# A change to a kernel

A Trainium2 kernel in raw Bass. Each change is traced through the code before it is run; then its result is given, and at the end why.

## The inputs

From the reference program:

~~~python
D_MODEL = 1024
BATCH = 1
SEQ = 256
DEPTH = 1
N_HEADS_A = 8
HEAD_DIM = 64
WIDTH_A = N_HEADS_A * HEAD_DIM
IDX_HEADS = 8
IDX_DIM = 64
TOPK_MAX = 256
N_HEADS_B = 8
WIDTH_B = N_HEADS_B * HEAD_DIM
N_BUCKETS = 32
MAX_DISTANCE = 128
PEER_HEADS = 8
N_KEYS = 128
N_EXPERTS = N_KEYS * N_KEYS
PEER_QDIM = 256
PEER_HALF = PEER_QDIM // 2
PEER_TOPK = 16
Q_BLOCK = 128
TOK_CHUNK = 128
EPS = 1e-6
IN_SPLIT_SIZES = (WIDTH_A, WIDTH_A, WIDTH_A,
                  IDX_HEADS * IDX_DIM, IDX_DIM, IDX_HEADS,
                  WIDTH_B, WIDTH_B, WIDTH_B,
                  D_MODEL, D_MODEL)
IN_WIDTH = 3 * WIDTH_A + IDX_HEADS * IDX_DIM + IDX_DIM + IDX_HEADS + 3 * WIDTH_B + 2 * D_MODEL
N_META = 16
NORM_EPS = 1e-6
SSM_WIDTH = D_MODEL // 2
SSM_GROUP = 16
SSM_GROUPS = SSM_WIDTH // SSM_GROUP
SSM_STATE = 64
ML_WIDTH = D_MODEL
ML_HEADS = 4
ML_HEAD_DIM = ML_WIDTH // ML_HEADS
ML_CHUNK = 64
ML_CONV = 4
ML_QKV_BLOCK = 4
PEER_NKEYS = 128
PEER_HALF_2 = PEER_QDIM // 2
def setup_inputs(seed=0):
    out = dict(first_inputs(seed))
    for name, value in second_inputs(seed + 1).items():
        if name != "x":
            out[name + "_2"] = value
    return out
def setup_inputs(seed=0):
    import zlib
    import numpy as np
    out = dict(_drawn_inputs(seed))
    spreads = {}
    factors = {'b_ada': 3.443,
     'norm1_g': 2.896,
     'norm2_g': 2.737,
     'ssm_a_re_2': 64.0,
     'ssm_a_im_2': 39.536,
     'ssm_log_dt_2': 43.128,
     'ssm_b_re_2': 52.456,
     'ssm_b_im_2': 51.352,
     'ssm_c_re_2': 52.552,
     'ssm_c_im_2': 50.632,
     'ssm_w_glu_2': 11.217,
     'ssm_b_glu_2': 191.916,
     'ml_conv_b_2': 3.104,
     'ml_norm_g_2': 4.787,
     'norm2_g_2': 5.036,
     'final_norm_g_2': 21.984,
     'ml_skip_2': 3.291}
    for name, (base, spread) in spreads.items():
        noise = np.random.default_rng([zlib.crc32(name.encode()), seed]).standard_normal(out[name].shape)
        drawn = base * np.exp(spread * noise) if base else spread * noise
        out[name] = __import__('jax').numpy.asarray(drawn.astype(out[name].dtype))
    for name, factor in factors.items():
        out[name] = (out[name] * factor).astype(out[name].dtype)
    return out
~~~

## The kernel

This version passes the check below. Parts that the changes do not touch are left out, as marked.

~~~python
import math
from contextlib import ExitStack
import numpy as np
import concourse.bass as bass
from concourse import mybir
F32 = mybir.dt.float32
I32 = mybir.dt.int32
U32 = mybir.dt.uint32
ALU = mybir.AluOpType
ACT = mybir.ActivationFunctionType
AX = mybir.AxisListType
P = 128
D = 1024
KD = D // P
# ... lines 15 to 26 left out
NKEYS = 128
EPS = 1e-6
S5G, S5C, S5N = 32, 16, 64
# ... lines 30 to 35 left out
GATHERED = 96
SHARED, SETS = 4, 2
FRONT = GATHERED + SHARED
SPREAD_END = GATHERED + SHARED * SETS
DENSE = TOK - SPREAD_END
PLACE_FROM = 42
SHARED_TOKENS_AFTER = (4, 8)
GATES_FROM = 52
# ... lines 44 to 50 stand in the diff
ADA_SLOTS = 8
# ... lines 52 to 59 left out
BUFFERS = 4
# ... lines 61 to 130 left out
        self.sem, self.base = sem, CREDIT
    def at(self, n):
        return n + self.base
    def advance(self, n):
        self.base += n
# ... lines 136 to 143 left out
    def then(self, ins):
        self(ins)
        self.wait()
class K:
    pass
def load(k, sp, n):
    what, at, unit, size = LOADS[n]
# ... lines 151 to 158 left out
def refill(k, sp, n, used, counts, after=None):
# ... lines 160 to 267 left out
def opening_inputs(k, vecs, row, rel, pt):
    nc, args = k.nc, k.args
    by_act, by_dve, squared, totalled = k.act_emptied, k.dve_emptied, k.sq_ready, k.extra_tile
    evac = copy_to(k, pt)
    with ExitStack() as ctx:
# ... lines 273 to 275 left out
        with nc.Block() as block:
# ... lines 277 to 375 left out
            def _(dve):
# ... lines 377 to 387 left out
                def scale(c):
                    nc.vector.tensor_tensor(sq[:, c, :], x[:, c, :], rs[:, 0, :], ALU.mult).then_inc(k.scaled.sem, 1)
                dve.wait_ge(k.x_dma, 16)
                for n in range(2):
                    part = slice(4 * n, 4 * n + 4)
# ... lines 393 to 415 left out
    for sig in (by_act, by_dve):
        sig.advance(NIN1 // 2)
    for sig in (k.scaled, k.weights_ready):
        sig.advance(KD)
    for sig in (k.act_step, k.rooted, k.inverted, k.probs_ready, k.qk_ready, totalled):
# ... lines 421 to 490 left out
def block1_attention(k, pt, v, kit, wi, bias0, bias1, yt):
# ... lines 492 to 496 left out
    with ExitStack() as ctx:
        sb = lambda n, s: ctx.enter_context(nc.sbuf_tensor(n, s, F32))
# ... lines 499 to 509 left out
        qk, mid, prob, flipped, copied, valued, done = (k.qk_ready, k.weights_ready, k.probs_ready, k.trans_ready,
# ... lines 511 to 726 left out
    for sig in (qk, mid, prob, flipped, copied, valued, done):
        sig.advance(n_items)
    for sig in (logit, idx):
        sig.advance(n_idx)
    for sig in (idx_relu, idx_used):
        sig.advance(2 * n_idx)
    for sig in (k.extra_tile, k.extra_out):
        sig.advance(EXTRA)
    k.at += EXTRA // 2
def merge1(k, pt, yt, merged):
    nc = k.nc
    with ExitStack() as ctx:
        part = ctx.enter_context(nc.sbuf_tensor("part", [P, 4, TOK], F32))
# ... lines 740 to 790 left out
def project_and_square(k, src, gate, sq, root, held=None, late=False):
    nc = k.nc
    added, squared, made = k.dve_emptied, k.sq_ready, k.tile_ready
    first_late = ADA_IN1 + LATE_MERGE
    with nc.Block() as block:
# ... lines 796 to 817 left out
        def _(dve):
            if held is not None:
                gain, inverse = held
# ... lines 821 to 825 left out
            for i in range(KD):
                x, ps = k.x[:, i, META:], k.bank[i % 7][:, 0:TOK]
                dve.wait_ge(made.sem, made.at(i + 1))
                if gate is None:
                    nc.vector.tensor_tensor(x, ps, x, ALU.add).then_inc(added.sem, 1)
                else:
                    nc.vector.scalar_tensor_tensor(x, ps, gate[:, i:i + 1], x, ALU.mult, ALU.add).then_inc(added.sem, 1)
# ... lines 833 to 844 left out
        def _(act):
            nc.scalar.activation(k.eps[:, 1:2], k.eps[:, 0:1], ACT.Sqrt)
            for i in range(KD):
# ... lines 848 to 851 left out
                act.wait_ge(added.sem, added.at(i + 1))
                nc.scalar.activation(sq[:, i, :], k.x[:, i, META:], ACT.Square).then_inc(squared.sem, 1)
            act.wait_ge(k.probs_ready.sem, k.probs_ready.at(1))
            nc.scalar.activation(root, k.bank[7][:, 0:TOK], ACT.Sqrt, bias=k.eps[:, 0:1], scale=1.0 / D)
    k.at += KD // 2
# ... lines 857 to 863 stand in the diff
    NP, NS = GATHERED, SPREAD_END
    S = P // SHARED
    NB = NKEYS
# ... lines 867 to 870 left out
    GROUP, BUF = 4, 4
    NGROUPS = DENSE // GROUP
    after = [GATES_FROM + g * (LAST_GATES - GATES_FROM) // (NGROUPS - 1) for g in range(NGROUPS)]
# ... lines 874 to 883 stand in the diff
        work = sb("work", [P, 4096])
        rows = sb("expert_rows", [P, BUFFERS, 2 * D])
        picked = sb("picked", [P, 3, P])
        index = sb("expert_index", [P, TT, P], I32)
        best_i = sb("best_index", [P, LISTS, PK], U32)
        pos = sb("top_pos", [P, HALF, PK], U32)
        whole = sb("picked_int", [P, P], I32)
        htok = sb("h_tokens", [P, D])
        tmp = sb("expert_act", [P, 3, DENSE])
# ... lines 893 to 897 left out
        placed = sb("shared_pairs", [P, 2, SHARED * SETS])
# ... lines 899 to 941 left out
        pick = picked[:, :, :].rearrange("p a t -> p (a t)")
        root1, root2 = pick[:, 0:TOK], tmp[:, :, :].rearrange("p a t -> p (a t)")[:, 0:TALL]
        msq = pick[:, TOK:].rearrange("p (k t) -> p k t", t=META)
        inv1, inv2, inv12 = k.choice[:, 2, :], htok[:, 0:TALL], htok[:, TALL:TALL + TOK]
        both = htok[:, TALL + TOK:TALL + TOK + KD]
        g1, g2 = k.vec("final_g"), k.vec("norm1_g_2")
# ... lines 948 to 953 stand in the diff
                def load_ahead(c):
                    if c < AHEAD:
                        sp.dma_start(ahead_tile(c), k.args["ut" + layer][AHEAD_UPS[c], :, :]).then_inc(k.ahead_loaded[c], 16)
                sp.dma_start(rows[:, BUFFERS - 1, :], k.args["dense"][DENSE_AT["keys" + layer], :, :]).then_inc(k.keys_dma, 16)
# ... lines 958 to 961 left out
                if last:
                    for c in range(0, KD, 2):
                        sp.wait_ge(k.recip_ready.sem, k.recip_ready.at(c + 2))
                        sp.dma_start(out[:, c:c + 2, :], k.h[:, c:c + 2, 0:TOK]).then_inc(k.out_dma, 16)
                    sp.wait_ge(k.out_dma, 16 * KD // 2)
            @block.gpsimd
# ... lines 968 to 974 stand in the diff
                        pool.wait_ge(k.listed.sem, k.listed.at(2))
# ... lines 976 to 982 stand in the diff
            @block.tensor
            def _(pe):
# ... lines 985 to 996 left out
                def score(m):
                    tt, q = m // 4, m % 4
                    if m == 0:
                        pe.wait_ge(k.keys_dma, 16 * int(layer))
# ... lines 1001 to 1011 left out
                def up(e):
                    if e in AHEAD_UPS:
                        i = AHEAD_UPS.index(e)
                        pe.wait_ge(k.ahead_loaded[i], 16 * int(layer))
# ... lines 1016 to 1151 left out
            def _(act):
# ... lines 1153 to 1156 left out
                def geld(e):
# ... lines 1158 to 1165 left out
                def weigh_hots(g):
                    act.wait_ge(k.hots.sem, k.hots.at(g + 1))
                    for q in range(GROUP):
                        t = SPREAD_END + g * GROUP + q
                        ins = nc.scalar.activation(first[:, g % BUF, q, :], first[:, g % BUF, q, :], ACT.Copy,
                                                   scale=k.choice[:, 2, t:t + 1])
# ... lines 1172 to 1240 left out
                def widen(m):
                    tokens = slice(GATHERED + SHARED * m, GATHERED + SHARED * (m + 1))
                    nc.scalar.activation(wide.rearrange("p (k a b) -> p k a b", k=KD, a=SHARED),
                                         k.h[:, :, tokens].unsqueeze(3).broadcast_to([P, KD, SHARED, S]), ACT.Copy)\
                        .then_inc(k.widened.sem, 1)
                def shared_tokens(m):
                    for n in range(2):
                        act.wait_ge(k.flipped.sem, k.flipped.at(2 * m + n + 5))
                        nc.scalar.activation(htok_shared[m][:, n * 512:(n + 1) * 512], k.bank[2 * m + n][:, :], ACT.Copy)\
# ... lines 1250 to 1256 stand in the diff
                    if p == late + 5:
# ... lines 1258 to 1267 left out
                for n in range(2):
                    act.wait_ge(k.joined.sem, k.joined.at(4 * n + 4))
# ... lines 1270 to 1275 left out
                act.wait_ge(k.totalled.sem, k.totalled.at(1))
# ... lines 1277 to 1282 left out
                for i in range(KD):
                    act.wait_ge(k.joined.sem, k.joined.at(KD + i + 1))
# ... lines 1285 to 1289 left out
                act.wait_ge(k.totalled.sem, k.totalled.at(2 if last else 3))
# ... lines 1291 to 1295 left out
            def _(dve):
                ch = Chain(dve, k.dve_step)
                def turn(n):
                    ch(nc.vector.tensor_copy(extra[(n - 1) * Q:n * Q, :], acc[X, :]))
                    ch.wait()
                    if n < 3:
                        ch(nc.vector.memset(acc[X, :], 0.0))
                        ch(nc.vector.tensor_copy(htok[X, :], htok[n * Q:(n + 1) * Q, :]))
                        ch.wait()
                def dot(p):
                    u = rows[:, p % BUFFERS, 0:D]
                    dve.wait_ge(k.row_dma[p % BUFFERS], 16 * (k.rows_taken + p // BUFFERS + 1))
                    nc.vector.tensor_tensor_reduce(u, u, htok[:, :] if p < NP else htok_shared[(p - NP) // SHARED], 1.0, 0.0, ALU.mult, ALU.add,
                                                   dots[:, p:p + 1]).then_inc(k.dotted.sem, 1)
                def add(p):
                    dve.wait_ge(k.paired.sem, k.paired.at(p + 1))
                    if p:
                        dve.wait_ge(k.added.sem, k.added.at(p))
                    v, total = rows[:, p % BUFFERS, D:], acc[:, :] if p < NP else acc_shared[(p - NP) // SHARED]
                    if p in (NP, NP + SHARED):
                        ins = nc.vector.tensor_scalar(total, v, pcoef[:, p:p + 1], None, ALU.mult)
                    else:
# ... lines 1318 to 1329 stand in the diff
                            nc.vector.tensor_tensor(acc[T, :], acc[T, :], extra[T, :], ALU.add).then_inc(k.summed.sem, 1)
# ... lines 1331 to 1350 left out
                def select(tt, half):
# ... lines 1352 to 1404 left out
                    if half:
                        if tt:
                            dve.wait_ge(k.copied.sem, k.copied.at(3))
                            shared = k.choice[:, :, GATHERED:SPREAD_END]
                            nc.vector.scalar_tensor_tensor(shared[:, 1, :], shared[:, 0, :], float(NKEYS), shared[:, 1, :],
                                                           ALU.mult, ALU.add).then_inc(k.coded.sem, 1)
# ... lines 1411 to 1433 left out
                def one_hots(g):
                    dve.wait_ge(k.gated.sem, k.gated.at(g - BUF + 1))
                    dve.wait_ge(k.copied.sem, k.copied.at(3 if SPREAD_END + (g + 1) * GROUP <= P else 4))
# ... lines 1437 to 1441 left out
                def multiply(g):
                    e = after[g] + 1
                    a = A[:, 0:e, g * GROUP:(g + 1) * GROUP]
# ... lines 1445 to 1456 stand in the diff
                    for kk in range(KD):
                        nc.vector.scalar_tensor_tensor(k.h[:, kk, half], k.x[:, kk, META + tt * P:META + (tt + 1) * P],
                                                       gain[:, kk:kk + 1], inverse[:, half], ALU.mult, ALU.mult)\
# ... lines 1460 to 1473 left out
                for e in range(GATES_FROM, NB + 2):
                    for g in groups_after(e + 2):
# ... lines 1476 to 1490 stand in the diff
                    if gate is None:
# ... lines 1492 to 1494 left out
                    ins.then_inc(k.joined.sem, 1)
                def scale_out(cols, n, lead):
                    dve.wait_ge(k.rooted.sem, k.rooted.at(n if last else 2 * n - 1))
                    ch.then(nc.vector.reciprocal(inv1[:, cols], root1[:, cols]))
                    if last:
                        for kk in range(KD):
                            ins = nc.vector.scalar_tensor_tensor(k.h[:, kk, cols], real(kk, cols), gain_out[:, kk:kk + 1],
                                                                 inv1[:, cols], ALU.mult, ALU.mult)
                            if n == 2:
                                ins.then_inc(k.recip_ready.sem, 1)
                        return
                    dve.wait_ge(k.totalled.sem, k.totalled.at(2 * n))
# ... lines 1507 to 1513 left out
                    for kk in range(KD):
                        nc.vector.scalar_tensor_tensor(k.h[:, kk, META + cols.start:META + cols.stop], real(kk, cols),
                                                       both[:, kk:kk + 1], inv12[:, cols], ALU.mult, ALU.mult)
                        if lead:
                            ins = nc.vector.scalar_tensor_tensor(k.h[:, kk, 0:META], meta[:, kk, :], g2[:, kk:kk + 1],
                                                                 inv2[:, 0:META], ALU.mult, ALU.mult)
                            if kk == KD - 1:
                                ins.then_inc(k.front_scaled.sem, 1)
# ... lines 1522 to 1531 left out
                for i in range(KD):
# ... lines 1533 to 1538 left out
                    if not last and i:
                        dve.wait_ge(k.joined.sem, k.joined.at(KD + i))
                        nc.vector.tensor_tensor(sq[:, i - 1, back], real(i - 1, back), real(i - 1, back), ALU.mult)\
                            .then_inc(k.dense_squared.sem, 1)
                if not last:
                    dve.wait_ge(k.joined.sem, k.joined.at(2 * KD))
                    nc.vector.tensor_tensor(sq[:, KD - 1, back], real(KD - 1, back), real(KD - 1, back), ALU.mult)\
                        .then_inc(k.dense_squared.sem, 1)
# ... lines 1547 to 1549 left out
    for sig in {scaled, normed}:
# ... lines 1551 to 1555 left out
    for sig in (k.shifted, k.exped, k.chosen):
        sig.advance(TT)
    for sig in (k.hots, k.spread, k.gated, k.evicted, k.multiplied):
        sig.advance(NGROUPS)
    for sig in (k.pre, k.geld, k.w_used):
        sig.advance(NB)
    k.weighed.advance(len(mixed))
    for sig in (k.dotted, k.carried, k.paired, k.added):
        sig.advance(NS)
    k.widened.advance(SETS)
    for sig in (k.summed, k.pool_step, k.coded, k.placed):
# ... lines 1567 to 1573 left out
    if last:
        k.recip_ready.advance(KD)
# ... lines 1576 to 1587 stand in the diff
    HG = S5G // 2
    with ExitStack() as ctx:
        pw = ctx.enter_context(nc.sbuf_tensor(k.name("s5_pw"), [P, 4, S5G], F32))
        t2 = mixed[:, :, :].rearrange("p a n -> p (a n)").rearrange("p (g m) -> p g m", g=HG)
        with nc.Block() as block:
# ... lines 1593 to 1596 left out
            def _(pe):
                for j in range(NTILES):
# ... lines 1599 to 1611 left out
                        ins = nc.tensor.matmul(out, left, right, start=kk == 0, stop=kk == KD - 1)
# ... lines 1613 to 1620 stand in the diff
                        nc.scalar.activation(ux[:, j, :], k.bank[(j + EARLY_BANK) % BANKS][:, 0:TALL], ACT.Copy).then_inc(k.act_emptied.sem, 1)
# ... lines 1622 to 1624 left out
                    if j == 20:
                        act.wait_ge(k.qk_ready.sem, k.qk_ready.at(1))
                        b = s5_input_blocks(s5)
                        for r in range(2):
                            own, opposite = k.const[:, C_GRP][:, r:r + 1], s5.opposite[:, r:r + 1]
# ... lines 1630 to 1643 stand in the diff
                ch.then(pool.memset(cgrp[:, :, :, :], 0.0))
                pool.wait_ge(k.qk_ready.sem, k.qk_ready.at(1))
                for n in range(2):
                    for r in range(2):
                        nc.gpsimd.tensor_copy(cgrp[:, n, :, 48 * r:48 * r + S5C],
                                              cfold[:, n, :, :].rearrange("p (i r) c -> p i r c", r=2)[:, :, r, :])
# ... lines 1650 to 1701 stand in the diff
                ch.then(nc.vector.tensor_tensor(cfold[:, 0, :, :], cfold[:, 0, :, :], cfold[:, 1, :, :], ALU.subtract))
                ch.then(nc.vector.tensor_tensor(cfold[:, 1, :, :], cr, fi, ALU.mult))
                ch.then(nc.vector.tensor_tensor(cr, ci, fr, ALU.mult))
# ... lines 1705 to 1734 left out
                    n *= 2
# ... lines 1736 to 1743 stand in the diff
    return s5.bgrp[:, :, :, :].rearrange("p a j m -> p (a j m)").rearrange("p (r n c m) -> p r n c m", r=2, n=2, c=4)
def s5_branch(k, ux, mixed, zg, s5):
    nc = k.nc
    rad, rot, cgrp, z, tin = s5.rad, s5.rot, s5.cgrp, s5.z, s5.tin
# ... lines 1748 to 1756 left out
    result, gate = k.bank[6], k.bank[7][:, 0:TOK]
# ... lines 1758 to 1859 left out
    for sig in (bu, bused, scanned):
# ... lines 1861 to 1865 left out
    for sig in (k.extra_tile, k.extra_out):
# ... lines 1867 to 1871 left out
    at = [0]
# ... lines 1873 to 1889 left out
    ml.late = (spare[:, 0:TOK], spare[:, TOK:2 * TOK - P + META])
    ml.den = spare[:, 512:512 + 2 * MH * TT].rearrange("p (a h t) -> p a h t", a=2, h=MH)
    ml.root = spare[:, 544:544 + 3 * MH * TT].rearrange("p (a h t) -> p a h t", a=3, h=MH)
    after = ml.bd.rearrange("p m n -> p (m n)")
# ... lines 1894 to 1898 left out
    ml.weigh, low = [], 0
# ... lines 1900 to 2086 left out
    for sig in (rowed, flipped):
        sig.advance(2)
    for sig in (k.sq_ready, k.recip_ready, k.act_step):
# ... lines 2090 to 2103 left out
def mlstm_heads(k, zg, ml):
    nc = k.nc
    scored, masked, decayed, weighed, summed, used, valued = (k.qk_ready, k.recip_ready, k.act_emptied, k.weights_ready,
# ... lines 2107 to 2110 left out
    qkv, vn, sel, rows, wcol, floor, weigh, late, skipped, ht = (ml.qkv, ml.vn, ml.sel, ml.rows, ml.wcol, ml.floor, ml.weigh,
# ... lines 2112 to 2117 left out
    with nc.Block() as block:
# ... lines 2119 to 2123 left out
        def _(pe):
# ... lines 2125 to 2143 left out
            def turn(h):
                pe.wait_ge(scaled.sem, scaled.at(2 * h + 2))
                for o in range(2):
                    for tt in range(TT):
                        ins = nc.tensor.transpose(k.bank[(2, 3, 0, 1)[h]][:, o * TOK + tt * P:o * TOK + (tt + 1) * P],
                                                  hz[:, h, tt, o * P:(o + 1) * P], k.const[:, C_ID])
                ins.then_inc(turned.sem, 1)
# ... lines 2151 to 2169 left out
        def _(act):
            def scale(h):
# ... lines 2172 to 2193 left out
        def _(dve):
# ... lines 2195 to 2208 left out
            def gate(h):
# ... lines 2210 to 2220 left out
            def invert(h):
                dve.wait_ge(rooted.sem, rooted.at(h + 1))
                nc.vector.reciprocal(root[:, 2, h, :], root[:, 1, h, :]).then_inc(inverted.sem, 1)
# ... lines 2224 to 2241 left out
    for sig in (summed, used, valued, turned, rooted, inverted):
        sig.advance(MH)
    for sig in (masked, decayed, weighed):
        sig.advance(3 * MH)
    for sig in (gated, squared, scaled):
        sig.advance(2 * MH)
    k.pool_step.advance(1)
SIGNALS = ("w_used", "tile_ready", "act_emptied", "dve_emptied", "dve_step", "act_step", "pool_step", "sq_ready",
# ... lines 2250 to 2256 stand in the diff
    def name(n):
# ... lines 2258 to 2260 left out
    with ExitStack() as ctx:
        sb = lambda n, s, d=F32: ctx.enter_context(nc.sbuf_tensor(n, s, d))
        k.counters = {n: Signal(ctx.enter_context(nc.semaphore(n))) for n in SIGNALS + PEER_SIGNALS}
        (k.w_used, k.tile_ready, k.act_emptied, k.dve_emptied, k.dve_step, k.act_step, k.pool_step, k.sq_ready,
         k.recip_ready, k.qk_ready, k.weights_ready, k.probs_ready, k.trans_ready, k.ada_done, k.bias_rows, k.extra_tile, k.extra_out, k.squared, k.rooted, k.inverted,
         k.scaled, k.turned) = (k.counters[n] for n in SIGNALS)
# ... lines 2267 to 2273 stand in the diff
        k.ada_more = [ctx.enter_context(nc.semaphore(f"ada_more{i}")) for i in range(ADA_SLOTS)]
        k.ahead_loaded = [ctx.enter_context(nc.semaphore(f"ahead_loaded{i}")) for i in range(AHEAD)]
        k.row_dma = [ctx.enter_context(nc.semaphore(f"row_dma{i}")) for i in range(BUFFERS)]
        k.keys_dma, k.cond_dma, k.rel_dma, k.vec_dma, k.const_dma, k.x_dma, k.bias_dma, k.s5_dma, k.ml_dma, k.out_dma = (
            ctx.enter_context(nc.semaphore(n)) for n in ("keys_dma", "cond_dma", "rel_dma", "vec_dma", "const_dma", "x_dma", "bias_dma", "s5_dma", "ml_dma", "out_dma"))
        k.bank = [ctx.enter_context(nc.psum_tensor(f"bank{i}", [P, 512], F32)) for i in range(BANKS)]
        k.bias_dram = nc.dram_tensor("bias_rows", (P, HEADS, 3 * P), F32, kind="Internal").ap()
        k.ring = sb("ring", [P, HALVES, D])
        k.x = sb("x", [P, KD, TALL])
# ... lines 2283 to 2290 left out
        k.mod = sb("mod", [P, 6 * KD])
        k.gain = sb("gain", [P, 2, KD])
        k.choice = sb("choice", [P, 3, TOK])
        def done(what):
            return stop == what
        def finish(src):
            with nc.Block() as block:
                @block.sync
                def _(sp):
                    sp.dma_start(out, src).then_inc(k.out_dma, 16)
                    sp.wait_ge(k.out_dma, 16)
# ... lines 2302 to 2308 left out
        with ExitStack() as ctx1:
            sb1 = lambda n, s: ctx1.enter_context(nc.sbuf_tensor(n, s, F32))
# ... lines 2311 to 2327 left out
            if done("att"):
                return finish(yt[:, :, :])
            merge1(k, pt, yt, merged)
# ... lines 2331 to 2337 stand in the diff
            return finish(k.h[:, :, META:])
        with ExitStack() as ctx1:
            sb1 = lambda n, s: ctx1.enter_context(nc.sbuf_tensor(n, s, F32))
            zg = sb1("z_gates", [P, 24, TOK])
            mixed = sb1("mixed", [P, KD, TOK])
# ... lines 2343 to 2355 stand in the diff
                    s5.bm = sb3("s5_b", [P, 4, 2 * S5N])
                    s5.opposite = sb3("s5_opposite", [P, 2])
                    s5.z = sb3("s5_z", [P, 2, TALL])
# ... lines 2359 to 2390 left out
def layout(a):
# ... lines 2392 to 2402 left out
    part = lambda i: w[:, o[i]:o[i + 1]]
# ... lines 2404 to 2407 left out
    for at, i in ((0, 4), (64, 4), (128, 5)):
# ... lines 2409 to 2460 left out
def kernel(**inputs):
# ... lines 2462 to 2465 left out
    args = {n: nc.dram_tensor(f"in_{n}", x.shape, F32, kind="ExternalInput").ap() for n, x in arrays.items()}
# ... lines 2467 to 2470 left out
~~~

## The check

Each version is built for the chip and then run in the instruction-level simulator with its race detector on. The run must end, and the outputs must be finite and agree with the reference within bounds. A version can fail by a data race, a semaphore race, a deadlock, NaN or inf, wrong values, a read of memory that it has not written, or a refusal by the build. The simulator fills memory that was never written with NaN and refuses most reads of bytes that still belong to an earlier tile. The race detector takes semaphore waits and drains, with what follows from them, as order. Queue order serves between TensorE's matmuls and transposes, except in the row-tile case below; on another engine it does not order a compute instruction's write after an earlier compute instruction's read, whatever the distance. It also counts as data races, when nothing orders them, two engines on one PSUM bank and 32-partition quadrant, reads included; two matmuls from different row tiles of one tiling mode into one bank and quadrant; and two Pool instructions in which different Q7 cores both read or both write the same 16 partitions, the cores being counted from each operand's start partition. A wait on an engine's compute instruction covers its earlier compute instructions. Most reads of SBUF or PSUM bytes last written under another tensor's name are refused, padding included.

## Change 1, to the kernel above

~~~diff
--- before.py
+++ after.py
@@ -44,7 +44,7 @@
 LAST_GATES = 125
 EARLY_TILES, EARLY_BANK = 4, 2
 EARLY_PAIRS, IN_SELECT = 24, 20
-PAIR_AT = (3, 5, 7, 9, 11, 13, 15, 17, 19, 22, 24, 26, 28, 30, 32, 34, 36, 38, 40, 42, 45, 46, 48, 50)
+PAIR_AT = (3, 5, 7, 9, 11, 13, 15, 17, 19, 22, 24, 26, 28, 30, 32, 34, 36, 38, 40, 42, 45, 47, 51, 53)
 EXP_AFTER = 40
 CHOICE_AFTER = (6, 50)
 ADA_TILES = 6 * KD
@@ -857,7 +857,7 @@
     k.probs_ready.advance(1)
     for sig in (added, squared, made):
         sig.advance(KD)
-def peer_layer(k, layer, gelu, gate, gain, shift, out=None):
+def peer_layer(k, layer, gelu, gate, gain, shift, out=None, s5=None):
     nc = k.nc
     T, X = slice(0, GATHERED), slice(GATHERED, P)
     Q = P - GATHERED
@@ -874,10 +874,14 @@
     groups_after = lambda e: [g for g in range(NGROUPS) if after[g] == e]
     filled = [GROUP * sum(1 for g in range(NGROUPS) if after[g] < e) for e in range(NB)]
     mixed = [e for e in range(NB) if filled[e]]
-    pairs_in = lambda e: range(EARLY_PAIRS + max(0, e - GATES_FROM) // 2, EARLY_PAIRS + max(0, e + 1 - GATES_FROM) // 2)
+    turn_at = GATES_FROM + 1 + 2 * (Q - EARLY_PAIRS)
+    def pairs_in(e):
+        if e <= GATES_FROM or (e - GATES_FROM) % 2 == 0 or e == turn_at:
+            return []
+        return [EARLY_PAIRS + (e - GATES_FROM) // 2 - (1 if e > turn_at else 0)]
     pair_after = lambda e: [p for p in range(EARLY_PAIRS) if PAIR_AT[p] == e] + list(pairs_in(e))
     scores_after = lambda n: [n // 4 - 1] if n % 4 == 1 and n > 1 else []
-    late = EARLY_PAIRS + (NB - GATES_FROM) // 2
+    late = EARLY_PAIRS + (NB - GATES_FROM) // 2 - 1
     with ExitStack() as ctx:
         sb = lambda n, s, d=F32: ctx.enter_context(nc.sbuf_tensor(k.name(n), s, d))
         A = sb("expert_coef", [P, NB, DENSE])
@@ -948,6 +952,8 @@
         meta = k.x[:, :, 0:META]
         early_squares = 2 if last else 3 + KD
         real = lambda i, cols: k.x[:, i, META + cols.start:META + cols.stop]
+        par = pick[:, 0:3 * S5G].rearrange("p (a g) -> p a g", a=3)
+        scratch = pick[:, 3 * S5G:9 * S5G].rearrange("p (a g) -> p a g", a=6)
         with nc.Block() as block:
             @block.sync
             def _(sp):
@@ -968,7 +974,20 @@
             def _(pool):
                 pool.memset(acc[:, :], 0.0).then_inc(k.pool_step.sem, 1)
                 pool.wait_ge(k.listed.sem, k.listed.at(1))
+                def weigh(e):
+                    t = filled[e]
+                    pool.wait_ge(k.geld.sem, k.geld.at(e + 1))
+                    pool.wait_ge(k.evicted.sem, k.evicted.at(t // GROUP))
+                    nc.gpsimd.tensor_tensor(A[:, e, 0:t], tmp[:, e % 3, 0:t], A[:, e, 0:t], ALU.mult)\
+                        .then_inc(k.weighed.sem, 1)
+                done = [0]
+                def weigh_to(e):
+                    while done[0] < len(mixed) and mixed[done[0]] < e:
+                        weigh(mixed[done[0]])
+                        done[0] += 1
                 for p in range(NS):
+                    if p - BUFFERS + 1 > EARLY_PAIRS:
+                        weigh_to(next((e for e in range(GATES_FROM, NB) if p - BUFFERS + 1 in pairs_in(e)), NB) if p - BUFFERS + 1 < late else NB)
                     if p == BUFFERS - 1:
                         pool.wait_ge(k.scored.sem, k.scored.at(8))
                     if p == NP:
@@ -976,7 +995,7 @@
                     if p >= BUFFERS:
                         pool.wait_ge(k.added.sem, k.added.at(p - BUFFERS + 1))
                     if p > late + 1:
-                        pool.wait_ge(k.w_used.sem, k.w_used.at(3 * (p - late - 1)))
+                        pool.wait_ge(k.w_used.sem, k.w_used.at(59 * (p - late - 1) // 20))
                     pool.indirect_dma_start(rows[:, p % BUFFERS, :], None, table,
                                             bass.IndirectOffsetOnAxis(pindex[:, p:p + 1], 0))\
                         .then_inc(k.row_dma[p % BUFFERS], 16)
@@ -1250,7 +1269,17 @@
                             .then_inc(k.copied.sem, 1)
                 act.wait_ge(k.gated.sem, k.gated.at(NGROUPS))
                 widen(0)
+                if s5 is not None:
+                    act.dma_start(par, k.args["s5_par"]).then_inc(k.s5_dma, 16)
                 for p in range(late, NS):
+                    if s5 is not None and p == late + 8:
+                        act.wait_ge(k.s5_dma, 16)
+                        nc.scalar.activation(scratch[:, 0, :], par[:, 2, :], ACT.Exp).then_inc(k.s5_stepped.sem, 1)
+                    if s5 is not None and p == late + 11:
+                        act.wait_ge(k.s5_angled.sem, k.s5_angled.at(1))
+                        nc.scalar.activation(s5.phs[:, 1, :], scratch[:, 2, :], ACT.Sin)
+                        nc.scalar.activation(scratch[:, 3, :], scratch[:, 2, :], ACT.Sin, scale=0.5)
+                        nc.scalar.activation(scratch[:, 1, :], scratch[:, 1, :], ACT.Tanh).then_inc(k.s5_turned.sem, 1)
                     if p == late + 3:
                         shared_tokens(0)
                         widen(1)
@@ -1318,12 +1347,12 @@
                         ins = nc.vector.scalar_tensor_tensor(total, v, pcoef[:, p:p + 1], total, ALU.mult, ALU.add)
                     ins.then_inc(k.added.sem, 1)
                 def pair(p):
-                    if p:
+                    if p and p != Q:
                         add(p - 1)
                     if p == 0:
                         dve.wait_ge(k.copied.sem, k.copied.at(2))
                         dve.wait_ge(k.pool_step.sem, k.pool_step.at(1))
-                    elif p % Q == 0 and p <= NP:
+                    elif p % Q == 0 and Q < p <= NP:
                         dve.wait_ge(k.added.sem, k.added.at(p))
                         turn(p // Q)
                         if p == NP:
@@ -1445,12 +1474,6 @@
                     dve.wait_ge(k.evicted.sem, k.evicted.at(g + 1))
                     nc.vector.tensor_tensor(a, k.bank[4 + g % 3][:, :].rearrange("p (q n) -> p n q", q=GROUP)[:, 0:e, :], a,
                                             ALU.mult).then_inc(k.multiplied.sem, 1)
-                def weigh(e):
-                    t = filled[e]
-                    dve.wait_ge(k.geld.sem, k.geld.at(e + 1))
-                    dve.wait_ge(k.evicted.sem, k.evicted.at(t // GROUP))
-                    nc.vector.tensor_tensor(A[:, e, 0:t], tmp[:, e % 3, 0:t], A[:, e, 0:t], ALU.mult)\
-                        .then_inc(k.weighed.sem, 1)
                 for tt in range(TT):
                     half = slice(tt * P, (tt + 1) * P)
                     ch.then(nc.vector.reciprocal(inverse[:, half], root[:, half]))
@@ -1476,15 +1499,66 @@
                         one_hots(g)
                     for g in groups_after(e - 2):
                         multiply(g)
-                    if e - 1 in mixed:
-                        weigh(e - 1)
+                    if e == turn_at:
+                        add(Q - 1)
+                        dve.wait_ge(k.added.sem, k.added.at(Q))
+                        turn(1)
                     for p in pairs_in(e) if e < NB else ():
                         pair(p)
                 dve.wait_ge(k.placed.sem, k.placed.at(1))
                 ch(nc.vector.tensor_copy(pgate[:, NP:], placed[:, 1, :]))
                 nc.vector.tensor_copy(pindex[:, NP:], placed[:, 0, :]).then_inc(k.listed.sem, 1)
+                step = lambda i: scratch[:, i, :]
+                def s5_angles():
+                    turn_of = 2 * math.pi
+                    p1 = float(np.float32(round(turn_of * 256) / 256))
+                    p2 = float(np.float32(round((turn_of - p1) * 2 ** 20) / 2 ** 20))
+                    p3 = float(np.float32(turn_of - p1 - p2))
+                    dve.wait_ge(k.s5_stepped.sem, k.s5_stepped.at(1))
+                    ch.then(nc.vector.tensor_tensor(step(1), par[:, 0, :], step(0), ALU.mult))
+                    ch.then(nc.vector.tensor_tensor(step(2), par[:, 1, :], step(0), ALU.mult))
+                    ch.then(nc.vector.tensor_scalar(step(3), step(2), 1 / turn_of, None, ALU.mult))
+                    ch.then(nc.vector.tensor_copy(whole[:, 0:S5G], step(3)))
+                    ch.then(nc.vector.tensor_copy(step(3), whole[:, 0:S5G]))
+                    for part in (p1, p2, p3):
+                        ch.then(nc.vector.scalar_tensor_tensor(step(2), step(3), -part, step(2), ALU.mult, ALU.add))
+                    for sign in (1.0, -1.0):
+                        ch.then(nc.vector.tensor_scalar(step(3), step(2), sign, math.pi, ALU.mult, ALU.is_gt))
+                        ch.then(nc.vector.scalar_tensor_tensor(step(2), step(3), -sign * turn_of, step(2), ALU.mult, ALU.add))
+                    ch.then(nc.vector.tensor_scalar(step(2), step(2), math.pi, -math.pi, ALU.min, ALU.max))
+                    nc.vector.tensor_scalar(step(1), step(1), 0.5, None, ALU.mult).then_inc(k.s5_angled.sem, 1)
+                def s5_rotation():
+                    dve.wait_ge(k.s5_turned.sem, k.s5_turned.at(1))
+                    ch.then(nc.vector.tensor_scalar(step(4), step(1), -1.0, 1.0, ALU.mult, ALU.add))
+                    ch.then(nc.vector.reciprocal(step(5), step(4)))
+                    ch.then(nc.vector.scalar_tensor_tensor(step(4), step(1), 2.0, step(5), ALU.mult, ALU.mult))
+                    ch.then(nc.vector.tensor_scalar(s5.rad[:, :], step(4), 1.0, None, ALU.add))
+                    ch.then(nc.vector.tensor_tensor(step(5), step(3), step(3), ALU.mult))
+                    ch.then(nc.vector.tensor_scalar(s5.phs[:, 0, :], step(5), -2.0, 1.0, ALU.mult, ALU.add))
+                    ch.then(nc.vector.tensor_tensor(step(4), step(4), s5.phs[:, 0, :], ALU.mult))
+                    ch.then(nc.vector.scalar_tensor_tensor(step(4), step(5), -2.0, step(4), ALU.mult, ALU.add))
+                    ch.then(nc.vector.tensor_tensor(step(5), s5.rad[:, :], s5.phs[:, 1, :], ALU.mult))
+                def s5_factors():
+                    ch.then(nc.vector.tensor_tensor(step(0), par[:, 0, :], par[:, 0, :], ALU.mult))
+                    ch.then(nc.vector.tensor_tensor(step(1), par[:, 1, :], par[:, 1, :], ALU.mult))
+                    ch.then(nc.vector.tensor_tensor(step(0), step(0), step(1), ALU.add))
+                    ch.then(nc.vector.reciprocal(step(1), step(0)))
+                    ch.then(nc.vector.tensor_tensor(step(2), step(4), par[:, 0, :], ALU.mult))
+                    ch.then(nc.vector.tensor_tensor(step(3), step(5), par[:, 1, :], ALU.mult))
+                    ch.then(nc.vector.tensor_tensor(step(2), step(2), step(3), ALU.add))
+                    ch.then(nc.vector.tensor_tensor(s5.fold[:, 0, :], step(2), step(1), ALU.mult))
+                    ch.then(nc.vector.tensor_tensor(step(2), step(5), par[:, 0, :], ALU.mult))
+                    ch.then(nc.vector.tensor_tensor(step(3), step(4), par[:, 1, :], ALU.mult))
+                    ch.then(nc.vector.tensor_tensor(step(2), step(2), step(3), ALU.subtract))
+                    ch.then(nc.vector.tensor_tensor(s5.fold[:, 1, :], step(2), step(1), ALU.mult))
                 for p in range(late, NS - 1):
                     pair(p)
+                    if s5 is not None and p == late + 9:
+                        s5_angles()
+                    if s5 is not None and p == late + 12:
+                        s5_rotation()
+                    if s5 is not None and p == late + 14:
+                        s5_factors()
                 add(NS - 2)
                 def join(i, cols, ps):
                     x = real(i, cols)
@@ -1576,12 +1650,15 @@
     else:
         k.inverted.advance(2)
         k.front_scaled.advance(1)
+    if s5 is not None:
+        for sig in (k.s5_stepped, k.s5_angled, k.s5_turned):
+            sig.advance(1)
         k.dense_squared.advance(KD)
     k.rows_taken += NS // BUFFERS
     k.at += NC2 + NR + NB
 def block2_inputs(k, ux, zg, mixed, s5):
     nc = k.nc
-    par, rad, phs, tmp, tmpi = s5.par, s5.rad, s5.phs, s5.tmp, s5.tmpi
+    phs = s5.phs
     cmat, cfold, rot, bm, cgrp = s5.cmat, s5.cfold, s5.rot, s5.bm, s5.cgrp
     re, im = slice(0, S5N), slice(S5N, 2 * S5N)
     NTILES, NUX, NFEATURE = 28, 12, 20
@@ -1613,8 +1690,6 @@
                     ins.then_inc(k.tile_ready.sem, 1)
             @block.scalar
             def _(act):
-                act.wait_ge(k.s5_dma, 48)
-                nc.scalar.activation(tmp[:, 0, :], par[:, 2, :], ACT.Exp).then_inc(k.recip_ready.sem, 1)
                 for j in range(NTILES):
                     act.wait_ge(k.tile_ready.sem, k.tile_ready.at(j + 1))
                     if j < NUX:
@@ -1630,14 +1705,8 @@
                             nc.scalar.activation(b[:, r, 0, :, :], s5.bm[:, :, :], ACT.Copy, scale=own)
                             nc.scalar.activation(b[:, r, 1, :, 0:S5N], s5.bm[:, :, S5N:], ACT.Copy, scale=own)
                             nc.scalar.activation(b[:, r, 1, :, S5N:], s5.bm[:, :, 0:S5N], ACT.Copy, scale=opposite)
-                    if j == 1:
-                        act.wait_ge(k.sq_ready.sem, k.sq_ready.at(1))
-                        nc.scalar.activation(phs[:, 1, :], tmp[:, 2, :], ACT.Sin).then_inc(k.recip_ready.sem, 1)
-                        nc.scalar.activation(tmp[:, 3, :], tmp[:, 2, :], ACT.Sin, scale=0.5).then_inc(k.recip_ready.sem, 1)
-                        nc.scalar.activation(tmp[:, 1, :], tmp[:, 1, :], ACT.Tanh).then_inc(k.recip_ready.sem, 1)
             @block.gpsimd
             def _(pool):
-                pool.dma_start(par[:, :, :], k.args["s5_par"]).then_inc(k.s5_dma, 16)
                 pool.dma_start(cmat[:, :, :, :], k.args["s5_c"]).then_inc(k.s5_dma, 16)
                 pool.dma_start(bm[:, :, :], k.args["s5_b"]).then_inc(k.s5_dma, 16)
                 ch = Chain(pool, k.pool_step)
@@ -1650,52 +1719,13 @@
             @block.vector
             def _(dve):
                 ch = Chain(dve, k.dve_step)
-                T = lambda i: tmp[:, i, :]
                 def masks():
                     ch(nc.vector.tensor_scalar(s5.opposite[:, :], k.const[:, C_GRP], -1.0, None, ALU.mult))
+                masks()
                 dve.wait_ge(k.s5_dma, 48)
-                dve.wait_ge(k.recip_ready.sem, k.recip_ready.at(1))
-                ch.then(nc.vector.tensor_tensor(T(1), par[:, 0, :], T(0), ALU.mult))
-                ch.then(nc.vector.tensor_tensor(T(2), par[:, 1, :], T(0), ALU.mult))
-                turn = 2 * math.pi
-                p1 = float(np.float32(round(turn * 256) / 256))
-                p2 = float(np.float32(round((turn - p1) * 2 ** 20) / 2 ** 20))
-                p3 = float(np.float32(turn - p1 - p2))
-                ch.then(nc.vector.tensor_scalar(T(3), T(2), 1 / turn, None, ALU.mult))
-                ch.then(nc.vector.tensor_copy(tmpi[:, :], T(3)))
-                ch.then(nc.vector.tensor_copy(T(3), tmpi[:, :]))
-                for part in (p1, p2, p3):
-                    ch.then(nc.vector.scalar_tensor_tensor(T(2), T(3), -part, T(2), ALU.mult, ALU.add))
-                for sign in (1.0, -1.0):
-                    ch.then(nc.vector.tensor_scalar(T(3), T(2), sign, math.pi, ALU.mult, ALU.is_gt))
-                    ch.then(nc.vector.scalar_tensor_tensor(T(2), T(3), -sign * turn, T(2), ALU.mult, ALU.add))
-                ch.then(nc.vector.tensor_scalar(T(2), T(2), math.pi, -math.pi, ALU.min, ALU.max))
-                nc.vector.tensor_scalar(T(1), T(1), 0.5, None, ALU.mult).then_inc(k.sq_ready.sem, 1)
-                masks()
-                dve.wait_ge(k.recip_ready.sem, k.recip_ready.at(4))
-                ch.then(nc.vector.tensor_scalar(T(4), T(1), -1.0, 1.0, ALU.mult, ALU.add))
-                ch.then(nc.vector.reciprocal(T(5), T(4)))
-                ch.then(nc.vector.scalar_tensor_tensor(T(4), T(1), 2.0, T(5), ALU.mult, ALU.mult))
-                ch.then(nc.vector.tensor_scalar(rad[:, :], T(4), 1.0, None, ALU.add))
-                ch.then(nc.vector.tensor_tensor(T(5), T(3), T(3), ALU.mult))
-                ch.then(nc.vector.tensor_scalar(phs[:, 0, :], T(5), -2.0, 1.0, ALU.mult, ALU.add))
-                ch.then(nc.vector.tensor_tensor(T(4), T(4), phs[:, 0, :], ALU.mult))
-                ch.then(nc.vector.scalar_tensor_tensor(T(4), T(5), -2.0, T(4), ALU.mult, ALU.add))
-                ch.then(nc.vector.tensor_tensor(T(5), rad[:, :], phs[:, 1, :], ALU.mult))
-                ch.then(nc.vector.tensor_tensor(T(0), par[:, 0, :], par[:, 0, :], ALU.mult))
-                ch.then(nc.vector.tensor_tensor(T(1), par[:, 1, :], par[:, 1, :], ALU.mult))
-                ch.then(nc.vector.tensor_tensor(T(0), T(0), T(1), ALU.add))
-                ch.then(nc.vector.reciprocal(T(1), T(0)))
-                ch.then(nc.vector.tensor_tensor(T(2), T(4), par[:, 0, :], ALU.mult))
-                ch.then(nc.vector.tensor_tensor(T(3), T(5), par[:, 1, :], ALU.mult))
-                ch.then(nc.vector.tensor_tensor(T(2), T(2), T(3), ALU.add))
-                ch.then(nc.vector.tensor_tensor(T(6), T(2), T(1), ALU.mult))
-                ch.then(nc.vector.tensor_tensor(T(2), T(5), par[:, 0, :], ALU.mult))
-                ch.then(nc.vector.tensor_tensor(T(3), T(4), par[:, 1, :], ALU.mult))
-                ch.then(nc.vector.tensor_tensor(T(2), T(2), T(3), ALU.subtract))
-                ch.then(nc.vector.tensor_tensor(T(7), T(2), T(1), ALU.mult))
-                fr = T(6).unsqueeze(2).broadcast_to([P, S5G, S5C])
-                fi = T(7).unsqueeze(2).broadcast_to([P, S5G, S5C])
+                fold = lambda n: s5.fold[:, n, :]
+                fr = fold(0).unsqueeze(2).broadcast_to([P, S5G, S5C])
+                fi = fold(1).unsqueeze(2).broadcast_to([P, S5G, S5C])
                 cr, ci = cmat[:, 0, :, :], cmat[:, 1, :, :]
                 ch.then(nc.vector.tensor_tensor(cfold[:, 0, :, :], cr, fr, ALU.mult))
                 ch.then(nc.vector.tensor_tensor(cfold[:, 1, :, :], ci, fi, ALU.mult))
@@ -1736,8 +1766,6 @@
     k.at += NTILES // 2
     k.tile_ready.advance(NTILES)
     k.act_emptied.advance(NTILES)
-    k.recip_ready.advance(4)
-    k.sq_ready.advance(1)
     k.qk_ready.advance(1)
 GLU_BANKS, READY_TILES = (4, 5, 0, 1), 3
 def s5_input_blocks(s5):
@@ -2250,7 +2278,7 @@
            "recip_ready", "qk_ready", "weights_ready", "probs_ready", "trans_ready", "ada_done", "bias_rows", "extra_tile", "extra_out", "squared", "rooted", "inverted", "scaled", "turned")
 PEER_SIGNALS = ("scored", "keyed", "flipped", "copied", "shifted", "exped", "chosen", "hots", "gated", "evicted",
                 "multiplied", "spread", "pre", "geld", "weighed", "dotted", "carried", "paired", "added", "listed", "summed",
-                "joined", "landed", "totalled", "dense_squared", "coded", "placed", "widened", "front_scaled")
+                "joined", "landed", "totalled", "dense_squared", "coded", "placed", "widened", "front_scaled", "s5_stepped", "s5_angled", "s5_turned")
 def build(nc, args, out, stop=None):
     k = K()
     k.nc, k.args, k.at, k.loaded, k.rows_taken, k.names = nc, args, 0, 0, 0, {}
@@ -2267,7 +2295,8 @@
         (k.scored, k.keyed, k.flipped, k.copied, k.shifted, k.exped, k.chosen, k.hots, k.gated, k.evicted,
          k.multiplied, k.spread, k.pre, k.geld, k.weighed, k.dotted, k.carried, k.paired, k.added, k.listed, k.summed,
          k.joined, k.landed, k.totalled, k.dense_squared, k.coded, k.placed,
-          k.widened, k.front_scaled) = (k.counters[n] for n in PEER_SIGNALS)
+          k.widened, k.front_scaled,
+          k.s5_stepped, k.s5_angled, k.s5_turned) = (k.counters[n] for n in PEER_SIGNALS)
         k.w_loaded = [ctx.enter_context(nc.semaphore(f"w_loaded{i}")) for i in range(HALVES)]
         k.ada_loaded = [ctx.enter_context(nc.semaphore(f"ada_loaded{i}")) for i in range(ADA_SLOTS)]
         k.late_loaded = [ctx.enter_context(nc.semaphore(f"late_loaded{i}")) for i in range(LATE_SLOTS)]
@@ -2331,7 +2360,10 @@
             project_and_square(k, merged, k.mod[:, 2 * KD:3 * KD], yt, k.choice[:, 0, :], late=True)
         if done("mix1"):
             return finish(real)
-        peer_layer(k, "1", ACT.Gelu, k.mod[:, 5 * KD:6 * KD], k.gain[:, 1, :], k.mod[:, 3 * KD:4 * KD])
+        s5 = K()
+        s5.rad, s5.phs, s5.fold = (ctx.enter_context(nc.sbuf_tensor(n, sh, F32)) for n, sh in
+                                   (("s5_radius", [P, S5G]), ("s5_phase", [P, 2, S5G]), ("s5_factor", [P, 2, S5G])))
+        peer_layer(k, "1", ACT.Gelu, k.mod[:, 5 * KD:6 * KD], k.gain[:, 1, :], k.mod[:, 3 * KD:4 * KD], s5=s5)
         if done("peer1"):
             return finish(real)
         if done("norm2"):
@@ -2343,13 +2375,7 @@
             with ExitStack() as ctx2:
                 ux = ctx2.enter_context(nc.sbuf_tensor("ux", [P, 12, TALL], F32))
                 with ExitStack() as ctx3:
-                    s5 = K()
                     sb3 = lambda n, sh, d=F32: ctx3.enter_context(nc.sbuf_tensor(n, sh, d))
-                    s5.par = sb3("s5_par", [P, 3, S5G])
-                    s5.rad = sb3("s5_radius", [P, S5G])
-                    s5.phs = sb3("s5_phase", [P, 2, S5G])
-                    s5.tmp = sb3("s5_tmp", [P, 8, S5G])
-                    s5.tmpi = sb3("s5_tmpi", [P, S5G], I32)
                     s5.cmat = sb3("s5_c", [P, 2, S5G, S5C])
                     s5.cfold = sb3("s5_cfold", [P, 2, S5G, S5C])
                     s5.rot = sb3("s5_rot", [P, 2, S5G, TALL])
~~~

### Trace

1. Hunks in order.
- `PAIR_AT`: entries 21 to 23 go from 46, 48, 50 to 47, 51, 53.
- `peer_layer` gains `s5`.
- `pairs_in` leaves a gap at `turn_at`; `late` drops by one.
- `par` and `scratch` are views of `picked`.
- `weigh` moves from Vector to Pool, between gathers; the `w_used` throttle changes.
- ScalarE gains the `s5_par` DMA, Exp, two Sins, Tanh.
- `pair` and the e-loop split off `add(Q - 1)` and `turn(1)`.
- Vector gains angles, rotation, factors.
- The advances change; `dense_squared.advance(KD)` now sits under `if s5 is not None`.
- `block2_inputs` loses that arithmetic, its DMA and five signal counts.
- Three semaphores and three long-lived tensors are added; five short-lived ones go.

2. Pair schedule. Q = 128 - 96 = 32 and turn_at = 52 + 1 + 2*8 = 69. e=53 gives pair 24, e=55 gives 25, e=67 gives 24+7 = 31, e=69 none, e=71 gives 24+9-1 = 32, e=127 gives 24+37-1 = 60. `late` = 24+38-1 = 61. Pairs 0 to 103 each occur once.

3. Is an add lost or doubled around the turn? `pair(31)` does `add(30)`. At e=69 `add(Q - 1)` adds 31, and `pair(32)` skips its add through `p != Q`. `pair(33)` adds 32. The turns at 64 and 96 remain, by `Q < p <= NP`. Closed.

4. Does `turn(1)` overwrite `htok[X, :]` under a reader? Its last reader is `dot(31)`, on the same Vector queue, which does not order a write after a read. `dve.wait_ge(k.added.sem, k.added.at(Q))` waits on `add(31)`, issued after that dot, so it covers the dot as well as the accumulator. Closed.

5. Pool `weigh`: operands `A` and `tmp` are float32 SBUF, legal on Pool. Who writes them? `tmp[:, e % 3, 0:t]` comes from ScalarE, covered by `geld.at(e + 1)`. For e=55, groups 0 and 1 (after 52 and 53) are filled and group 2 (after 55) is not, so t=8 and `evicted.at(2)` is the right count. `multiply(g)` touches rows 0 to after[g] of its group, while `weigh(e)` touches only groups with after[g] < e. The byte ranges are disjoint, so losing Vector order between them costs nothing.

6. Did `weighed` also stand for multiplies? A wait on Vector's `weighed` used to cover earlier Vector multiplies directly, and Pool's covers them only through Pool's own waits. A separate `multiplied` signal is incremented per group and `multiply` is unchanged, but the PE wait on it is left out. No printed line shows a missing wait.

7. Can Pool gathers and weighs block each other? At p=27 Pool waits `added.at(24)`, which is `add(23)` inside `pair(24)` at Vector step 53. It needs pair 23's coefficient, due at 53 by `PAIR_AT`, and pair 24 is listed after it. At p=28 Pool weighs 53 and 54, then waits `added.at(25)`, made at Vector step 55. At p=29 it weighs 55 and 56. Row 28 is first needed at e=61, well after those weighs. The old Vector loop weighed e at step e+1; Pool's weigh(55) needs only `added.at(25)`, from Vector step 55. Thus no later step is demanded for an odd e here.

8. Middle trip at the gap: p=34 weighs below 67 and waits `added.at(31)`, from `pair(31)` at 67. p=35 weighs 67 to 70, then waits `added.at(32)`, from step 69. p=36 weighs 71 and 72. `add(31)` at 69 needs the coefficient that ScalarE makes at 67. No cycle.

9. Last trip: p=63 looks up pair 60, e=127, and weighs through 126. It then waits `w_used.at(59 * 1 // 20)`, that is 2, before its gather. p=64 weighs 127. Could PE be waiting for 127 before its first down matmul? If PE waits per expert, experts 0 and 1 are not mixed and supply the two counts. If it waits once for all of `mixed`, this is a deadlock. The PE lines are left out. ScalarE itself is free: its `tmp` slot for 127 needs weigh 124 at most. The final threshold is 59*41//20 = 120, the same as the old 3*40 and below 128. Open only through unseen lines.

10. Do the shifted `PAIR_AT` entries stall Vector? The last early `pair(23)` needs pair 22's coefficient, now at 51 instead of 48. A cycle would need ScalarE to wait for one-hots before 51 while Vector still holds them behind pair 23. `weigh_hots` is visible, but its call site is not, and the groups start at 52. No cycle is shown.

11. The `picked` reuse: `par` covers columns 0 to 95, `scratch` 96 to 287, of 384. The DMA is issued after ScalarE's `gated.at(NGROUPS)`. All one-hots were made before that, those of the later groups after `copied.at(4)`, which follows the transposes. Vector work ahead of `hots` is covered as well. The DMA's readers on ScalarE follow `act.wait_ge(k.s5_dma, 16)`, the full count, as the Trainium skill's DMA page requires. Vector's reads follow through `s5_stepped`.

12. Does `root1` or `msq` collide with scratch? `root1` spans 0 to 255 and `msq` starts at 256, so scratch slot 5 overlaps `msq` by 32 columns. `root1` is written after `totalled`, which follows joins issued by Vector after the factors; each factor operation ends in `ch.then`. The `msq` writer is left out; if it comes after ScalarE's pair loop, the later `dotted` waits order it behind `s5_factors`, issued after pair 75. It closes on that condition only.

13. Handshake: ScalarE does Exp at p=69. Vector runs angles after pair 70. ScalarE waits `s5_angled` at p=72, and its earlier pair 71 follows angles on Vector. Vector waits `s5_turned` after pair 73, whose add needs pair 72, issued after Tanh. The signal on Tanh covers both Sins; `s5_angled` covers slot 2. Each Vector read-after-write has a `ch.then`, needed because the Trainium skill's VectorE page says the DRAIN does not make one safe. `whole` is int32 and replaces `tmpi`; its earlier uses precede completed Chain waits. The formulas match the removed ones, with slots 6 and 7 now `fold`.

14. `s5_dma`: 16 from `par`, fully awaited, plus two DMAs of 16 in `block2_inputs` makes 48; that wait needs all. The five removed increments (four `recip_ready`, one `sq_ready`) match the removed advances. `dense_squared` still advances in the one non-last call, the one given `s5`.

15. Space: the new tensors take 128+256+256 = 640 bytes in the outer stack, and the old inputs-only ones leave. The total cannot be formed. The names are unique and the lifetimes reach `s5_branch`.

16. Weighing: no printed line yields a certain fault. The riskiest new accesses are Pool's in-place `A` update, closed by `pool.wait_ge(k.evicted.sem, ...)` with `geld`, and the reused `picked` bytes. The leading residual risk is a deadlock at p=63 or around pair 23, then a race on slot 5 against `msq`. The forecast is a pass.

Verdict before the run: it passes the check (chance of passing: 66 in 100).

### Result

The version failed with a data race.

~~~text
RaceCondition: Single-core race (core 0)
WRITE(expert_act_0) without proper synchronization with prior op READ(expert_act_0) which is Pool instruction #151, but this WRITE is only synchronized with Pool instructions through #148.
Prior Instruction I-3109 :  PL TensorTensor wait:S[evicted]>=46 out=[dt.float32@expert_coef_0_set+19152:[[19456, 128], [1, 152]]] in=[dt.float32@expert_act_0_set:[[456, 128], [1, 152]], dt.float32@expert_coef_0_set+19152:[[19456, 128], [1, 152]]] op=AluOpType.mult  update:S[weighed]++1
Current Instruction I-7919 : ACT Activation wait:S[totalled]>=9 out=[dt.float32@expert_act_0_set:[[456, 128], [1, 16]]] in=[dt.float32@bank4_set:[[512, 128], [1, 16]], dt.float32@eps_set:[[2, 128], [1, 1]], 0.0009765625, 0] func=ActivationFunctionType.Sqrt 
~~~

## Trying a fix

Pool's `weigh(126)` is the read: 19152 = 126*152, 152 columns, slot 126 % 3 = 0. The write is ScalarE's Sqrt into 16 columns of `root2`, a view of `tmp`, after `totalled.at(1)` (9, base 8). Its order reaches only Pool #148, before #151; likely the slot-reuse wait of `geld(127)` on weigh 124 supplies it.
Moving `weigh` off Vector set this off: ScalarE's earlier `joined` waits used to cover every weigh on Vector's queue. The PE down matmul that waits for 126 is likely issued after this total.
ScalarE needs Pool's completed weighs before reusing `tmp`. `root2` spans 272 columns, so slot 1, read by `weigh(127)`, needs cover too. One full `weighed` count before the first root covers both slots.

~~~diff
--- before.py
+++ after.py
@@ -1303,4 +1303,5 @@
                         square(wsq, k.x, i, front, g1).then_inc(k.squared.sem, 1)
                 pair(NS - 1)
+                act.wait_ge(k.weighed.sem, k.weighed.at(len(mixed)))
                 act.wait_ge(k.totalled.sem, k.totalled.at(1))
                 if not last:
~~~

The full count, 75 for experts 53 to 127, orders both slots' last Pool reads before ScalarE's first `root2` write. Pool finishes weighing at p=64, and ScalarE's pair loop already depends on later gathers, so the wait adds no cycle. No count or space changes. The remaining risk is a fault hidden later: the shared `picked` bytes, the second block's inputs, or an order the old Vector weighs gave to a left-out line. A pass is likely. Chance of passing: 82 in 100.

The patched version stopped with an error in the simulator.

~~~text
RuntimeError: Attempt to update semaphore #206 s5_dma in software dma but it must start at 0 and instead its value is 16
~~~

### A second try, on top of the first

The run shows the first fault gone: the race on `expert_act_0` no longer appears, and a fault behind it does. The message says that a software DMA found `s5_dma` at 16, where it must start at 0. The 16 comes from the change's `act.dma_start(par, ...)`, a hardware-queue DMA in `peer_layer`. `block2_inputs` then issues the loads of `cmat` and `bm` from Pool, in software, on the same semaphore. Before the change all three loads were Pool's.
A repair can keep the two kinds apart. Issuing both loads from ScalarE makes every printed increment a hardware one and keeps Vector's count at 16 + 2*16 = 48. A separate semaphore for `par` would take one more and change that count. No other printed semaphore mixes kinds through this change.

~~~diff
--- before.py
+++ after.py
@@ -1692,4 +1692,6 @@
             @block.scalar
             def _(act):
+                act.dma_start(cmat[:, :, :, :], k.args["s5_c"]).then_inc(k.s5_dma, 16)
+                act.dma_start(bm[:, :, :], k.args["s5_b"]).then_inc(k.s5_dma, 16)
                 for j in range(NTILES):
                     act.wait_ge(k.tile_ready.sem, k.tile_ready.at(j + 1))
@@ -1709,6 +1711,4 @@
             @block.gpsimd
             def _(pool):
-                pool.dma_start(cmat[:, :, :, :], k.args["s5_c"]).then_inc(k.s5_dma, 16)
-                pool.dma_start(bm[:, :, :], k.args["s5_b"]).then_inc(k.s5_dma, 16)
                 ch = Chain(pool, k.pool_step)
                 ch.then(pool.memset(cgrp[:, :, :, :], 0.0))
~~~

ScalarE issues both loads before its tile loop, with nothing to wait for, so Vector's 48 is reached without a cycle. ScalarE reads `bm` after `qk_ready`, which Vector raises after that wait. The earlier wait for 16 precedes these increments in ScalarE's order, so they cannot race with it. The risk is a left-out Pool DMA on `s5_dma`, or a later fault in the second block or the second peer layer. A pass is likely. Chance of passing: 80 in 100.

The patched version passed the check.

The second run bears out the separation of DMA kinds on `s5_dma`; with the added `weighed` wait, the patch cures both faults in the simulator, and was not run on a chip. Pool gives up the `cmat` and `bm` loads, which ScalarE now issues before its tile loop. The reasons given for #148 and for the place of the down matmul guess at left-out lines. The second try's statement that Vector raises `qk_ready` after its wait for 48 rests on left-out lines too. No other printed place needs mending.

## Why change 1 failed

By the check's text, semaphore waits and drains, with what follows from them, order two engines. Before the change, `act.wait_ge(k.joined.sem, ...)` protected the reused `tmp` bytes, because the joins follow every weigh on Vector's queue. After it, the gathers' `row_dma` increments could not stand in: they report data landed, not completion of a Pool multiply.

The second fault has its own rule. The simulator's message requires zero when a software DMA takes up a semaphore, and the Trainium skill's DMA page says to dedicate one that is 0 at first DMA use. A total that comes out right, 48, does not meet that rule.

Harm from the first fault on a chip is unclear. Consecutive Pool instructions are no barrier between Q7 cores, so the later gathers alone do not guarantee the order. Yet the 41 gathers from 63 to 103, with throttling waits, lie between, so an overlap is improbable (not run).

The trace in hindsight. Step 12 tested the overlays of `picked`, naming `root1` and `msq`, but passed over the other half of the same line: `root2 = ... tmp[:, :, :].rearrange(...)[:, 0:TALL]`. Step 5 listed `tmp` as a Pool input and checked only who writes it first, not who overwrites it afterwards. Step 9 even wrote "its `tmp` slot for 127 needs weigh 124 at most", and used it only against deadlock.

Step 6 asked whether Vector's `weighed` had carried extra order, but looked only at multiplies. The reverse question, what later Vector signals such as `joined` had carried for `weigh`, was never put. The printed `root2` view and the `joined` waits raised it before the run.

Step 14 added the increments of `s5_dma` to 48 correctly, but did not ask which kind of DMA made each one, or what value Pool's first load would find. The lines `act.dma_start(par, ...)` and `pool.dma_start(cmat...)` showed the mixture. Step 16's statement that no printed line yields a certain fault is therefore false: these lines alone break the rule in the message.

The deadlock feared at p=63 and the `msq` race do not appear in the patched version, which leaves those lines unchanged. The pair schedule in step 2 holds.

To carry over. When an instruction moves to another engine, list every later overwrite of its inputs and every later access to its outputs, through all views of the buffers, and check that each is still ordered after it on the new engine, by semaphore waits and drains with what follows from them (between TensorE's matmuls and transposes queue order serves, except in the row-tile case); signals from the old engine, and completions of DMAs issued by the new one, do not by themselves cover its compute accesses. When a DMA moves, check also which kind of DMA each user of its semaphore issues and what value the first software DMA finds there, and not only the total.
